# A change to a kernel

A Trainium2 kernel in raw Bass. Each change is traced through the code before it is run; then its result is given, and at the end why.

## The inputs

From the reference program:

~~~python
D_MODEL = 1024
BATCH = 1
SEQ = 128
DEPTH = 2
DEC_BATCH = 1
DEC_SEQ = 512
PAST_LEN = 128
GRID_W = 64
N_HEADS = 16
N_KV_HEADS = 4
HEAD_DIM = D_MODEL // N_HEADS
AXIS_DIM = HEAD_DIM // 2
ROPE_THETA = 10000.0
Q_BLOCK = 128
N_ATTN_LAYERS = (DEPTH + 1) // 2
N_CONV_LAYERS = DEPTH // 2
CONV_W = 3
PEER_HEADS = 8
N_KEYS = 128
N_EXPERTS = N_KEYS * N_KEYS
D_KEY = 256
D_KEY_HALF = D_KEY // 2
PEER_TOPK = 16
TOK_BLOCK = 128
N_MOD = 6
EPS = 1e-6
kernel_name = "hybrid_dit_gqa_shortconv_peer_step"
_drawn_inputs = setup_inputs
def setup_inputs(seed: int = 0) -> dict:
    key = jax.random.key(seed)
    ks = jax.random.split(key, 24)
    f32 = jnp.float32
    D = D_MODEL
    nrm = lambda k, shape, s: jax.random.normal(k, shape, f32) * s
    qkv_cols = (N_HEADS + 2 * N_KV_HEADS) * HEAD_DIM
    return {
        "x_prompt": nrm(ks[0], (BATCH, SEQ, D), 1.0),
        "x_sample": nrm(ks[1], (DEC_BATCH, DEC_SEQ, D), 1.0),
        "cache_k": nrm(ks[2], (DEC_BATCH, N_ATTN_LAYERS, PAST_LEN, N_KV_HEADS, HEAD_DIM), 1.0),
        "cache_v": nrm(ks[3], (DEC_BATCH, N_ATTN_LAYERS, PAST_LEN, N_KV_HEADS, HEAD_DIM), 1.0),
        "c": nrm(ks[4], (DEC_BATCH, D), 1.0),
        "c_ctx": nrm(ks[5], (D,), 1.0),
        "w_ada": nrm(ks[6], (DEPTH, D, N_MOD * D), 0.5 * D ** -0.5),
        "b_ada": nrm(ks[7], (DEPTH, N_MOD * D), 0.02),
        "norm_mix": 1.0 + nrm(ks[8], (DEPTH, D), 0.02),
        "norm_ffn": 1.0 + nrm(ks[9], (DEPTH, D), 0.02),
        "norm_final": 1.0 + nrm(ks[10], (D,), 0.02),
        "w_qkv": nrm(ks[11], (N_ATTN_LAYERS, D, qkv_cols), D ** -0.5),
        "q_gain": 1.0 + nrm(ks[12], (N_ATTN_LAYERS, HEAD_DIM), 0.02),
        "k_gain": 1.0 + nrm(ks[13], (N_ATTN_LAYERS, HEAD_DIM), 0.02),
        "w_o": nrm(ks[14], (N_ATTN_LAYERS, N_HEADS * HEAD_DIM, D), (N_HEADS * HEAD_DIM) ** -0.5),
        "w_bcx": nrm(ks[15], (N_CONV_LAYERS, D, 3 * D), D ** -0.5),
        "conv_w": nrm(ks[16], (N_CONV_LAYERS, CONV_W, D), CONV_W ** -0.5),
        "conv_b": nrm(ks[17], (N_CONV_LAYERS, D), 0.02),
        "w_conv_out": nrm(ks[18], (N_CONV_LAYERS, D, D), D ** -0.5),
        "w_pq": nrm(ks[19], (DEPTH, D, PEER_HEADS * D_KEY), D ** -0.5),
        "sub_keys": nrm(ks[20], (DEPTH, PEER_HEADS, 2, N_KEYS, D_KEY_HALF), D_KEY_HALF ** -0.5),
        "u_exp": nrm(ks[21], (DEPTH, N_EXPERTS, D), D ** -0.5),
        "v_exp": nrm(ks[22], (DEPTH, N_EXPERTS, D), PEER_HEADS ** -0.5),
    }
def setup_inputs(seed=0):
    import zlib
    import numpy as np
    out = dict(_drawn_inputs(seed))
    spreads = {}
    factors = {'cache_k': 5.233,
     'cache_v': 4.45,
     'norm_mix': 2.99,
     'norm_ffn': 4.348,
     'norm_final': 8.329,
     'q_gain': 8.0,
     'k_gain': 2.833,
     'conv_b': 27.588}
    for name, (base, spread) in spreads.items():
        noise = np.random.default_rng([zlib.crc32(name.encode()), seed]).standard_normal(out[name].shape)
        drawn = base * np.exp(spread * noise) if base else spread * noise
        out[name] = __import__('jax').numpy.asarray(drawn.astype(out[name].dtype))
    for name, factor in factors.items():
        out[name] = (out[name] * factor).astype(out[name].dtype)
    return out
~~~

## The kernel

This version passes the check below. Parts that the changes do not touch are left out, as marked.

~~~python
import math
import numpy as np
import concourse.bass as bass
from concourse import mybir
P = 128
ALU = mybir.AluOpType
ACT = mybir.ActivationFunctionType
F32 = mybir.dt.float32
F32R = mybir.dt.float32r
U32 = mybir.dt.uint32
AX_X = mybir.AxisListType.X
D = 1024
DJ = D // P
NS = 512
NP = 128
NT = NS + NP
TT = NT // P
DEPTH = 2
HEADS, KVH, HD = 16, 4, 64
GRID_W = 64
PH, NKEY, TOPK = 8, 128, 16
HC = PH * 2
# ... lines 23 to 25 left out
RAW = 4
NB_E = NKEY
TG = 16
GROUP = 8
N_ADA, N_QKV, N_WO, N_PQ, N_BCX, N_CO = 48, 12, 8, 16, 24, 8
STREAM = [("ada", N_ADA), ("qkv", N_QKV), ("wo", N_WO), ("pq", N_PQ), ("ada1", N_ADA), ("dense0", 2 * NB_E),
          ("bcx", N_BCX), ("co", N_CO), ("pq1", N_PQ), ("dense1", 2 * NB_E)]
RAW_AT, SPLIT_AT, PROJ_AT = {}, {}, {}
_raw = _split = _proj = 0
for _name, _n in STREAM:
    RAW_AT[_name], SPLIT_AT[_name], PROJ_AT[_name] = _raw, _split, _proj
# ... lines 37 to 41 left out
OH_BLOCKS = 16
LEAD, BETWEEN = (12, 20), 12
SEG = [[LEAD[l] + t * (OH_BLOCKS + BETWEEN) for t in range(TT - 1)] for l in range(DEPTH)]
OH_AT = [{SEG[l][t] + j: t * OH_BLOCKS + j for t in range(TT - 1) for j in range(OH_BLOCKS)} for l in range(DEPTH)]
# ... lines 46 to 48 left out
    at = []
# ... lines 50 to 59 left out
C_MEAN, C_HEAD, C_SWAP, C_ID, C_IOTA, C_COS, C_SIN, C_SEL = 0, 128, 256, 384, 512, 640, 1152, 1664
C_ALL = 1672
def hybrid_step(nc, xT, cond, consts, wstream, bada, gains, hgain, convp, kcache, vcache, subk,
                u_exp, v_exp, u_blocks, v_blocks, g_dram, ge_dram, x_dram, yT, k_new, v_new):
    off = [16512]
    def sb(name, shape, dt, at=None):
        size = int(np.prod(shape[1:])) * 4
        if at is None:
            at = off[0]
            off[0] += size
        return nc.alloc_sbuf_tensor_at(name, shape, dt, offset=at), at
    X, at_X = sb("X", [P, DJ, NT], F32)
    H, at_H = sb("H", [P, DJ, NT], F32)
    HH, at_HH = sb("HH", [P, DJ, NT], F32R)
    HL, _ = sb("HL", [P, DJ, NT], F32R)
    BIG, at_BIG = sb("BIG", [P, HC, NT], F32)
    RW, _ = sb("RW", [P, RAW, DJ, P], F32)
    SH, _ = sb("SH", [P, 2, DJ, P], F32R)
    SL, _ = sb("SL", [P, 2, DJ, P], F32R)
    SK, _ = sb("SK", [P, HC, NKEY], F32)
    CO, _ = sb("CO", [P, C_ALL], F32)
    CAND, at_CAND = sb("CAND", [P, PH, TOPK, TOPK], F32)
    WK, at_WK = sb("WK", [P, HC, NKEY], F32)
    HTOK, _ = sb("HTOK", [P, D], F32)
    ACC, _ = sb("ACC", [P, D], F32)
    small, _ = sb("small", [P, 768], F32)
    at_small = [off[0] - 3072]
    def tiny(name, n, dt=F32, shape=None):
        t, _ = sb(name, shape or [P, n], dt, at=at_small[0])
        at_small[0] += 32 * -(-n // 8)
        return t
    CS = tiny("CS", 16, shape=[P, DJ, 2])
    M = tiny("M", 192, shape=[P, DEPTH, N_ADA, 2])
    GS = tiny("GS", 64, shape=[P, DEPTH, 2, DJ, 2])
    BA = tiny("BA", 96, shape=[P, DEPTH, N_ADA])
    GN = tiny("GN", 40, shape=[P, 5, DJ])
    HG = tiny("HG", 10)
    CV = tiny("CV", 32, shape=[P, DJ, 4])
    EP = tiny("EP", 1)
    MX = tiny("MX", 2)
    NB = tiny("NB", 2)
# ... lines 101 to 106 stand in the diff
    IF, _ = sb("IF", [P, HC, TOPK], F32)
    TS, _ = sb("TS", [P, PH, TOPK], F32)
    PO, _ = sb("PO", [P, PH, TOPK], U32)
    AB, _ = sb("AB", [P, 2, PICKS], U32)
    ABF, _ = sb("ABF", [P, 2, PICKS], F32)
    I12, _ = sb("I12", [P, 2, PICKS], F32)
    EI, _ = sb("EI", [P, PICKS], U32)
    G, _ = sb("G", [P, PH, TOPK], F32)
    AA, _ = sb("AA", [P, PICKS], F32)
    WW, _ = sb("WW", [P, PICKS], F32)
    MR, _ = sb("MR", [P, 2, 2 * P], F32)
    CS4, _ = sb("CS4", [P, DJ, 32], F32)
    QB, _ = sb("QB", [P, 2, NT], F32, at=at_CAND)
# ... lines 120 to 126 stand in the diff
    GB = [sb(f"GB{k}", [P, NS // TG, GROUP, TG], F32, at=at)[0] for k, at in enumerate((at_BIG + 16384, at_HH))]
    GL, _ = sb("GL", [P, 4, NS], F32, at=at_BIG + 32768)
    WH, _ = sb("WH", [P, 4, NS], F32R, at=at_CAND)
    WL, _ = sb("WL", [P, 4, NS], F32R, at=at_WK)
    SQ, _ = sb("SQ", [P, 2, NT], F32, at=at_H)
    RN, _ = sb("RN", [P, 2, NT], F32, at=at_H + 2 * NT * 4)
    TR, _ = sb("TR", [P, 2, NS], F32, at=at_H + 4 * NT * 4)
    PR = [sb(f"PR{k}", [P, 2, NT], F32, at=at_H + at * NT * 4)[0] for k, at in enumerate((1, 5))]
# ... lines 135 to 140 stand in the diff
    RR, _ = sb("RR", [P, NT], F32, at=at_CAND + 2560)
    PS = nc.alloc_psum_tensor("PS", [P, 8, 512], F32)
    PSf = PS[:].rearrange("p b n -> p (b n)")
# ... lines 144 to 150 stand in the diff
        return ap.rearrange("p (b n) -> p b n", b=2)
    PIECES = ((NS, NT, 0), (0, NT // 2, 1), (NT // 2, NS, 1))
    MEAN, HEADM, SWAP, ID = (CO[:, c:c + P] for c in (C_MEAN, C_HEAD, C_SWAP, C_ID))
    IOTA = CO[:, C_IOTA:C_IOTA + NKEY]
# ... lines 155 to 157 left out
    sem = nc.alloc_semaphore
    x_in, small_in, const_in, cache_in = sem("x_in"), sem("small_in"), sem("const_in"), sem("cache_in")
    sk_in = sem("sk_in")
    raw_in = [sem(f"raw_in{k}") for k in range(RAW)]
    raw_used = sem("raw_used")
    hi_done = sem("hi_done")
    proj_done = sem("proj_done")
    evac_done = sem("evac_done")
    eps_done, cs_done, mod_done = sem("eps_done"), sem("cs_done"), sem("mod_done")
    row_copied, row_turned = sem("row_copied"), sem("row_turned")
    sq_done, var_done, rt_done, xn_done = sem("sq_done"), sem("var_done"), sem("rt_done"), sem("xn_done")
    h_done, hl_done = sem("h_done"), sem("hl_done")
    hsq_done, hvar_done, hrt_done, hq_done, hrot_done, hrope_done = (
        sem(n) for n in ("hsq_done", "hvar_done", "hrt_done", "hq_done", "hrot_done", "hrope_done"))
    score_done, nb_done, exp_done, p_done, pt_done, ptc_done, pv_done, o_done = (
# ... lines 173 to 179 stand in the diff
    sm_in, sm_out = sem("sm_in"), sem("sm_out")
# ... lines 181 to 184 left out
    a_done, g_done, acc_done, yt_done, peer_done = (
# ... lines 186 to 192 stand in the diff
    gb_in = [sem(f"gb_in{k}") for k in range(2)]
# ... lines 194 to 200 left out
    v_prod = sem("v_prod")
    v_acc = sem("v_acc")
    NORMS = [("mod", 0), ("peer", 0), ("mod", 1), ("peer", 1), ("final", 0)]
    UNITS = [(c, qt) for c in range(DJ) for qt in range(TT)]
# ... lines 205 to 219 stand in the diff
    def _(sp):
# ... lines 221 to 225 left out
        sp.dma_start(CV[:], convp).then_inc(small_in, 16)
        sp.dma_start(X[:], xT).then_inc(x_in, 16)
# ... lines 228 to 239 left out
        def experts(l):
# ... lines 241 to 300 left out
    def _(pool):
# ... lines 302 to 308 left out
        def experts(l):
            s0 = SPLIT_AT[f"dense{l}"]
            def low(r):
                if r < 2 * NB_E:
                    pool.wait_ge(hi_done, s0 + r + 1)
                    nc.gpsimd.tensor_tensor(SL[:, r % 2], RW[:, r % RAW], SH[:, r % 2].bitcast(F32),
                                            ALU.subtract).then_inc(raw_used, 1)
            def gather(table, first, p):
                n = l * 2 * PICKS + first + p
                pool.wait_ge(row_used, n + 1)
                pool.sem_inc(rows_asked)
                nc.gpsimd.indirect_dma_start(
                    ROWS[:, n % RING], None, table[l],
                    bass.IndirectOffsetOnAxis(ap=EI[:, p:p + 1], axis=0)).then_inc(row_in[n % RING], 16)
            low(0)
            for n in range(NB_E):
                low(n + 1)
                if n + 1 == PICK_AT[l][0]:
                    pool.wait_ge(ei_done, l + 1)
                for p in range(PICKS):
                    if PICK_AT[l][p] == n + 1:
                        gather(u_exp, 0, p)
            for n in range(NB_E):
                low(NB_E + n + 1)
                for p in range(PICKS):
                    if VPICK_AT[p] == n + 1:
                        gather(v_exp, PICKS, p)
# ... lines 336 to 342 left out
    def _(pe):
        mm = nc.tensor.matmul
        def modulation(name, first=0, end=N_ADA):
            g0 = RAW_AT[name] // RAW
            n0 = N_ADA // 2 * int(name == "ada1")
            def rows(i, h):
                for k in (2 * h, 2 * h + 1):
                    pe.wait_ge(raw_in[k], i * 16 + 16 * (g0 + 1))
                pe.wait_ge(row_copied, i * 2 + (n0 + h + 1))
                for j in range(DJ):
                    g = j % 4
                    last = mm(PSf[32 * g:32 * g + 32, 2560 + h * 1024:2816 + h * 1024].rearrange(
                        "p (k n) -> p k n", k=2), CS4[:, j], RW[:, 2 * h:2 * h + 2, j], start=(j < 4), stop=(j >= 4))
                last.then_inc(raw_used, 2)
            def turn(i, h):
                pe.wait_ge(row_copied, i * 2 + (n0 + h + 3))
                for k in range(2):
                    last = mm(PSf[:, bass.ds(i * (2 * RAW) + (6 * 512 + 4 * h + 2 * k), 2)],
                              MR[:, h, k * P:(k + 1) * P], SEL, start=True, stop=True)
                last.then_inc(row_turned, 1)
            i0, i1 = first // RAW, end // RAW
            rows(i0, 0)
            rows(i0, 1)
            turn(i0, 0)
            with pe.Fori(i0 + 1, i1) as i:
                rows(i, 0)
                turn(i - 1, 1)
# ... lines 370 to 414 stand in the diff
                pe.wait_ge(hrt_done, c)
            for b in range(2):
                last = mm(PS[:, 4 + b, 0:NT // 2], HEADM, SQ[:, c % 2, b * (NT // 2):(b + 1) * (NT // 2)],
                          start=True, stop=True)
            last.then_inc(hvar_done, 1)
        def swap_axes(c):
            pe.wait_ge(hq_done, c + 1)
# ... lines 422 to 434 stand in the diff
            c, qt = UNITS[n]
            if n > 0:
                pe.wait_ge(exp_done, 2 * n)
            keys = [(0, BIG[:, 8 + c // 4, 0:NS]), (NS, KC[:, c // 4])] if qt < 4 else [(0, BIG[:, 8 + c // 4, NS:NT])]
# ... lines 439 to 454 left out
        def values(n):
# ... lines 456 to 460 left out
            for kt in range(k):
                for half in range(2):
# ... lines 463 to 465 left out
                    elif kt < 4:
                        val = BIG[:, 10 + m, kt * P + a:kt * P + b]
                    else:
                        val = VC[:, m * P + a:m * P + b]
# ... lines 470 to 475 stand in the diff
                scores(n + 1)
            if n > 0:
                values(n - 1)
            turn(n, 0)
# ... lines 480 to 486 stand in the diff
                par = k % 2
                pe.wait_ge(evac_done, 2 + PROJ_AT[name] + k + 1)
                pe.wait_ge(sc_done, 2 + l * HC + k - 1)
                for slot, t in enumerate(SLOT_TILE):
# ... lines 491 to 506 stand in the diff
            last.then_inc(ht_ps, 1)
            if l == 0:
                pe.wait_ge(sc_done, 2 + HC)
                modulation("ada1", 0, N_ADA)
# ... lines 511 to 519 left out
            def quad(g):
                n, par = l * (NS // 4) + g, g % 2
                pe.wait_ge(oh_ready, n + 1)
# ... lines 523 to 529 stand in the diff
                pe.wait_ge(gelu_done, l * NB_E + n + 1)
                for j in range(DJ):
                    for q, (w, a) in enumerate(((SH, HH), (SH, HL), (SL, HH))):
                        last = mm(PS[:, n % 2], w[:, n % 2, j], a[:, j, 0:NS],
                                  start=(j == 0 and q == 0), stop=(j == DJ - 1 and q == 2))
                last.then_inc(a_prod, 1)
            def v_products(i):
                for k in range(4):
                    pe.wait_ge(raw_used, i * 4 + (r0 + NB_E + k + 1))
# ... lines 539 to 556 left out
            with pe.Fori(1, NB_E // 4 - 1) as i:
# ... lines 558 to 596 stand in the diff
                act.wait_ge(mod_done, 2)
            for j in range(DJ):
                act.wait_ge(xn_done, n * DJ + j + 1)
                if n == 4:
                    nc.scalar.activation(H[:, j], H[:, j], ACT.Copy, scale=GN[:, 4, j:j + 1]).then_inc(y_done, 1)
                    continue
                f = n % 2
                for s, (a, b) in enumerate(((NS, NT), (0, NS))):
                    nc.scalar.activation(H[:, j, a:b], H[:, j, a:b], ACT.Identity,
                                         scale=GS[:, n // 2, f, j, s:s + 1],
                                         bias=M[:, n // 2, 3 * f * DJ + j, s:s + 1])
                act.drain()
                nc.scalar.copy(HH[:, j], H[:, j]).then_inc(h_done, 1)
        def copy_rows(name, first=0, end=N_ADA):
            n0 = N_ADA // 2 * int(name == "ada1")
            with act.Fori(first // RAW, end // RAW) as i:
                for h in range(2):
                    act.wait_ge(raw_used, i * RAW + (RAW_AT[name] + 2 * h + 2))
                    act.wait_ge(row_turned, i * 2 + (n0 + h + 1))
                    nc.scalar.copy(MR[:, h], PSf[:, 2560 + h * 1024:2816 + h * 1024]).then_inc(row_copied, 1)
        act.sem_inc(row_copied, 2)
        act.wait_ge(eps_done, 1)
# ... lines 619 to 628 stand in the diff
        act.dma_start(VC[:], vcache).then_inc(cache_in, 16)
        def head_squares(c):
            act.wait_ge(evac_done, 2 + c + 1)
            if c > 1:
                act.wait_ge(hvar_done, c - 1)
            nc.scalar.square(SQ[:, c % 2], BIG[:, c]).then_inc(hsq_done, 1)
        def head_roots(c):
            act.wait_ge(hvar_done, c + 1)
# ... lines 637 to 650 stand in the diff
        def out_high(n):
            c, qt = UNITS[n]
            act.wait_ge(pv_done, n + 1)
            nc.scalar.copy(HH[:, c, qt * P:(qt + 1) * P], PSf[:, 3584:3584 + P]).then_inc(o_done, 1)
# ... lines 655 to 674 left out
                turned(n - 1)
# ... lines 676 to 690 stand in the diff
                scores_out(k)
            act.wait_ge(ht_ps, l + 1)
            nc.scalar.copy(HTOK[:], PSf[:, 1024:2048]).then_inc(ht_done, 1)
# ... lines 694 to 697 left out
            def high(r):
                act.wait_ge(raw_in[r % RAW], 16 * (g0 + r // RAW + 1))
# ... lines 700 to 706 left out
            def gelu(n):
# ... lines 708 to 710 left out
                nc.scalar.activation(GE[:, n % 4], PS[:, n % 2], ACT.Gelu_apprx_tanh).then_inc(gelu_done, 1)
            def layout(g):
# ... lines 713 to 717 left out
                    act.wait_ge(gw_done[tg % 2], 16 * (tg // 2))
# ... lines 719 to 724 stand in the diff
            def picks_out(t):
                act.wait_ge(pick_ps, l * 4 + t + 1)
                nc.scalar.copy(PK[:, t % 2].rearrange("p q t -> p (q t)"), PSf[:, 1024:1024 + 3 * P]).then_inc(pick_done, 1)
            def w_high(n):
                if n < NB_E:
                    act.wait_ge(w_done, l * NB_E + n + 1)
                    if n >= 4:
                        act.wait_ge(v_prod, l * NB_E + n - 3)
                    nc.scalar.copy(WH[:, n % 4], GL[:, n % 4]).then_inc(wh_done, 1)
            high(0)
            for n in range(NB_E):
# ... lines 736 to 739 left out
                    gelu(n - 1)
# ... lines 741 to 746 stand in the diff
                    w_high(n - (NB_E - 2))
            gelu(NB_E - 1)
            for n in range(NB_E):
# ... lines 750 to 752 left out
                if n == 0:
# ... lines 754 to 767 stand in the diff
        act.wait_ge(out_done, 48)
    @block.vector
    def _(dve):
        v = nc.vector
        def modulation(l):
            name = "ada1" if l else "ada"
            dve.wait_ge(row_turned, 2 + N_ADA // 2 * (l + 1))
            v.tensor_tensor(M[:, l], PSf[:, 3072:3072 + 96].rearrange("p (c s) -> p c s", s=2),
                            BA[:, l].unsqueeze(2).to_broadcast([P, N_ADA, 2]), ALU.add)
            dve.drain()
            for f in range(2):
                last = v.scalar_tensor_tensor(GS[:, l, f], M[:, l, (3 * f + 1) * DJ:(3 * f + 2) * DJ], 1.0,
                                              GN[:, 2 * l + f].unsqueeze(2).to_broadcast([P, DJ, 2]), ALU.add, ALU.mult)
            last.then_inc(mod_done, 1)
        def norm(n):
# ... lines 783 to 805 stand in the diff
                if k > 1:
                    dve.wait_ge(sc_ps, l * HC + k - 1)
                v.tensor_copy(halves(QB[:, k % 2]), ps_halves(k % 2)).then_inc(evac_done, 1)
        def gate_scalar(i, k, l, s):
            return M[:, l].rearrange("p c s -> p (c s)")[:, bass.ds(i * (2 * RAW) + (2 * 2 * DJ + 2 * k + s), 1)]
        def residual_out(name, n):
            with dve.Fori(0, n // RAW) as i:
                for k in range(RAW):
                    dve.wait_ge(proj_done, i * RAW + (PROJ_AT[name] + k + 3))
# ... lines 815 to 843 left out
        def route(n, picks_before):
# ... lines 845 to 866 left out
            if n % TT == 1:
                v.scalar_tensor_tensor(EI[:], I12[:, 0], float(NKEY), I12[:, 1], ALU.mult, ALU.add).then_inc(ei_done, 1)
            dve.wait_ge(sm_out, n + 1)
            v.tensor_reduce(Z[:], G[:], AX_X, ALU.add)
            dve.drain()
            v.reciprocal(Z[:], Z[:])
            dve.drain()
            v.tensor_tensor(G[:], G[:], Z[:].unsqueeze(2).to_broadcast([P, PH, TOPK]), ALU.mult)
        def experts(l):
# ... lines 876 to 887 stand in the diff
                n = l * 2 * PICKS + p
                wait_row(n)
                v.tensor_tensor_reduce(ROWS[:, n % RING], ROWS[:, n % RING], HTOK[:], 1.0, 0.0, ALU.mult, ALU.add,
# ... lines 891 to 953 left out
            dve.drain().then_inc(acc_done, 1)
            dve.wait_ge(v_prod, (l + 1) * NB_E)
            dve.wait_ge(x_back, 16 * (l + 1))
            for dj in range(DJ):
                x = X[:, dj, 0:NS]
                v.scalar_tensor_tensor(x, PS[:, dj], M[:, l, 5 * DJ + dj, 1:2], x, ALU.mult, ALU.add).then_inc(v_acc, 1)
# ... lines 960 to 966 stand in the diff
        dve.sem_inc(row_used, RING)
# ... lines 968 to 971 left out
        dve.drain()
# ... lines 973 to 979 stand in the diff
            v.tensor_tensor(BIG[:, c, 0:NS], BIG[:, c, 0:NS], COS, ALU.mult)
            dve.drain()
            v.tensor_tensor(BIG[:, c, 0:NS], BIG[:, c, 0:NS], TR[:, c % 2], ALU.add).then_inc(hrope_done, 1)
        def head_scale(c):
            dve.wait_ge(hrt_done, c + 1)
            v.reciprocal(RN[:, c % 2], RN[:, c % 2])
            dve.drain()
            v.scalar_tensor_tensor(BIG[:, c], BIG[:, c], HG[:, c:c + 1], RN[:, c % 2],
# ... lines 988 to 1002 stand in the diff
            at = slice(qt * P, (qt + 1) * P)
            v.tensor_tensor(HL[:, c, at], PSf[:, 3584:3584 + P], HH[:, c, at].bitcast(F32),
                            ALU.subtract).then_inc(oh_done, 1)
# ... lines 1006 to 1023 left out
        dve.drain().then_inc(act_lo, 1)
        residual_out("wo", N_WO)
        norm(1)
        dve.wait_ge(out_done, 32)
# ... lines 1028 to 1063 stand in the diff
        experts(1)
        norm(4)
# ... lines 1066 to 1084 left out
def kernel(x_prompt, x_sample, cache_k, cache_v, c, c_ctx, w_ada, b_ada, norm_mix, norm_ffn, norm_final,
# ... lines 1086 to 1094 left out
    wo = a["w_o"][0].reshape(HEADS, HD, D)[heads].reshape(D, D)
    bcx = cols(a["w_bcx"][0]).reshape(3, DJ, P, DJ, P)
    bcx = bcx[[1, 2, 0]].transpose(1, 0, 2, 3, 4).reshape(N_BCX, P, DJ, P)
# ... lines 1098 to 1136 left out
~~~

## The check

Each version is built for the chip and then run in the instruction-level simulator with its race detector on. The run must end, and the outputs must be finite and agree with the reference within bounds. A version can fail by a data race, a semaphore race, a deadlock, NaN or inf, wrong values, a read of memory that it has not written, or a refusal by the build. The simulator fills memory that was never written with NaN and refuses most reads of bytes that still belong to an earlier tile.

## Change 1, to the kernel above

~~~diff
--- before.py
+++ after.py
@@ -101,6 +101,7 @@
     RS = tiny("RS", 2)
     RI = tiny("RI", 2)
     Z = tiny("Z", 8)
+    TW = tiny("TW", 1)
     assert at_small[0] <= off[0]
     V16, _ = sb("V16", [P, HC, TOPK], F32)
     I16, _ = sb("I16", [P, HC, TOPK], U32)
@@ -120,7 +121,7 @@
     SC, _ = sb("SC", [P, TT, HC, NKEY], F32, at=at_BIG)
     ROWS, _ = sb("ROWS", [P, RING, D], F32, at=at_BIG)
     GT, _ = sb("GT", [P, 2, NKEY, TG], F32, at=at_X)
-    OH, _ = sb("OH", [P, 2, 4, 2, P], F32, at=at_H)
+    OH, _ = sb("OH", [P, 2, 2, 4, P], F32, at=at_H)
     PK, _ = sb("PK", [P, 2, 3, P], F32, at=at_H + 8192)
     GE, _ = sb("GE", [P, 4, NS], F32, at=at_H + 8192 + 3072)
     EQ, _ = sb("EQ", [P, PICKS, TOPK], F32, at=at_WK)
@@ -135,6 +136,9 @@
     PT, _ = sb("PT", [P, 2, NT], F32, at=at_H + 3 * NT * 4)
     KC, _ = sb("KC", [P, 2, P], F32, at=at_CAND)
     VC, _ = sb("VC", [P, 2 * P], F32, at=at_CAND + 1024)
+    SQR, _ = sb("SQR", [P, 3, NT], F32, at=at_WK)
+    HH2, _ = sb("HH2", [P, DJ, NT], F32R, at=at_BIG + DJ * NT * 4)
+    HL2, _ = sb("HL2", [P, DJ, NT], F32R, at=at_H)
     GC, _ = sb("GC", [P, NT], F32, at=at_WK)
     UU, _ = sb("UU", [P, NT], F32, at=at_WK + 2560)
     CC, _ = sb("CC", [P, NT], F32, at=at_CAND)
@@ -144,7 +148,7 @@
     def ps_pair(par):
         return PSf[:, par * 1024:par * 1024 + NT]
     def at_var(n):
-        return 2048 if n else 0
+        return 2048 if n % 2 else 0
     def ps_halves(par):
         return PS[:, 2 * par:2 * par + 2, 0:NT // 2]
     def halves(ap):
@@ -173,7 +177,8 @@
         sem(n) for n in ("score_done", "nb_done", "exp_done", "p_done", "pt_done",
                          "ptc_done", "pv_done", "o_done"))
     oh_done = sem("oh_done")
-    act_hi, act_lo = sem("act_hi"), sem("act_lo")
+    act_lo, conv_hi, conv_lo = sem("act_lo"), sem("conv_hi"), sem("conv_lo")
+    vt_ps, vt_done = sem("vt_ps"), sem("vt_done")
     sc_ps, sc_done = sem("sc_ps"), sem("sc_done")
     x_saved, x_back = sem("x_saved"), sem("x_back")
     ht_ps, ht_done = sem("ht_ps"), sem("ht_done")
@@ -186,7 +191,7 @@
         sem(n) for n in ("a_done", "g_done", "acc_done", "yt_done", "peer_done"))
     y_done, out_done = sem("y_done"), sem("out_done")
     pick_ready, pick_ps, pick_done = sem("pick_ready"), sem("pick_ps"), sem("pick_done")
-    oh_ready = sem("oh_ready")
+    oh_eq, oh_ready = sem("oh_eq"), sem("oh_ready")
     gq_done = sem("gq_done")
     gt_done = sem("gt_done")
     gw_done = [sem(f"gw_done{k}") for k in range(2)]
@@ -205,15 +210,11 @@
     def key_tiles(n):
         return 5 if UNITS[n][1] < 4 else 1
     TURNED = [sum(3 if key_tiles(b) > 1 else 2 for b in range(n + 1)) for n in range(len(UNITS))]
-    def wait_x(eng, n):
-        if n == 0:
-            eng.wait_ge(x_in, 16)
-        elif n in (1, 3):
-            last = PROJ_AT["pq"] if n == 1 else PROJ_AT["pq1"]
-            eng.wait_ge(evac_done, 2 + last)
-        else:
-            eng.wait_ge(peer_done, n // 2)
-            eng.wait_ge(v_acc, (n // 2) * DJ)
+    NORM_STEPS = [0]
+    for _n in range(5):
+        NORM_STEPS.append(NORM_STEPS[-1] + DJ + int(_n in (2, 4)))
+    def squares_of(n, j):
+        return SQR[:, j % 3] if n else H[:, j]
     block_cm = nc.Block()
     block = block_cm.__enter__()
     @block.sync
@@ -370,45 +371,61 @@
                 rows(i, 1)
                 turn(i, 0)
             turn(i1 - 1, 1)
-        def variance(n):
+        def variance(n, j):
+            pe.wait_ge(sq_done, NORM_STEPS[n] + j + 1)
+            at, sq = at_var(n), squares_of(n, j)
+            last = mm(PSf[:, at:at + NS], MEAN, sq[:, 0:NS], start=(j == 0), stop=(j == DJ - 1))
+            if n not in (2, 4):
+                last = mm(PSf[:, at + NS:at + NT], MEAN, sq[:, NS:NT], start=(j == 0), stop=(j == DJ - 1))
+            last.then_inc(var_done, 1)
+        def variance_prompt(n):
+            pe.wait_ge(sq_done, NORM_STEPS[n + 1])
             for j in range(DJ):
-                pe.wait_ge(sq_done, n * DJ + j + 1)
-                mm(PSf[:, at_var(n):at_var(n) + NS], MEAN, H[:, j, 0:NS], start=(j == 0), stop=(j == DJ - 1))
-                last = mm(PSf[:, at_var(n) + NS:at_var(n) + NT], MEAN, H[:, j, NS:NT], start=(j == 0), stop=(j == DJ - 1))
+                last = mm(PSf[:, NS:NT], MEAN, H[:, j, NS:NT], start=(j == 0), stop=(j == DJ - 1))
             last.then_inc(var_done, 1)
-        def chunk_product(k):
+        def chunk_product(k, hi=HH, lo=HL):
             for j in range(DJ):
-                for n, (w, a) in enumerate(((SH, HH), (SH, HL), (SL, HH))):
+                for n, (w, a) in enumerate(((SH, hi), (SH, lo), (SL, hi))):
                     st, sp_ = (j == 0 and n == 0), (j == DJ - 1 and n == 2)
                     for b in range(2):
                         last = mm(PS[:, 2 * (k % 2) + b, 0:NT // 2], w[:, k % 2, j],
                                   a[:, j, b * (NT // 2):(b + 1) * (NT // 2)], start=st, stop=sp_)
             return last
-        def chunk_product_tokens(k):
-            for t in range(TT):
-                for j in range(DJ):
-                    for n, (w, a) in enumerate(((SH, HH), (SH, HL), (SL, HH))):
-                        last = mm(PSf[:, (k % 2) * 1024 + t * P:(k % 2) * 1024 + (t + 1) * P],
-                                  a[:, j, t * P:(t + 1) * P], w[:, k % 2, j],
-                                  start=(j == 0 and n == 0), stop=(j == DJ - 1 and n == 2))
-            return last
+        def first_products(name, ready, base, hi=HH, lo=HL):
+            for k in range(2):
+                wait_chunk(PROJ_AT[name], RAW_AT[name], k)
+            for j in range(DJ):
+                pe.wait_ge(ready, base + j + 1)
+                for k in range(2):
+                    for n, (w, a) in enumerate(((SH, hi), (SH, lo), (SL, hi))):
+                        st, sp_ = (j == 0 and n == 0), (j == DJ - 1 and n == 2)
+                        for b in range(2):
+                            last = mm(PS[:, 2 * k + b, 0:NT // 2], w[:, k, j],
+                                      a[:, j, b * (NT // 2):(b + 1) * (NT // 2)], start=st, stop=sp_)
+                    if j == DJ - 1:
+                        last.then_inc(proj_done, 1)
         def wait_chunk(s, raw, k):
             pe.wait_ge(raw_used, raw + k + 1)
             pe.wait_ge(evac_done, s + k + 1)
-        def project(name, n):
-            with pe.Fori(0, n // RAW) as i:
-                for k in range(RAW):
-                    wait_chunk(i * RAW + PROJ_AT[name], i * RAW + RAW_AT[name], k)
-                    chunk_product(k).then_inc(proj_done, 1)
+        def project(name, first, n, hi=HH, lo=HL, norm=None):
+            for k in range(first, n):
+                wait_chunk(PROJ_AT[name], RAW_AT[name], k)
+                chunk_product(k, hi, lo).then_inc(proj_done, 1)
+                if norm is not None and k >= 2:
+                    variance(norm, k - 2)
+            if norm is not None:
+                variance(norm, DJ - 2)
+                variance(norm, DJ - 1)
         pe.sem_inc(proj_done, 2)
         pe.sem_inc(gq_done, 2)
         pe.sem_inc(row_turned, 2)
         pe.wait_ge(const_in, 16)
         pe.wait_ge(cs_done, 1)
         modulation("ada", 0, 8)
-        variance(0)
+        for j in range(DJ):
+            variance(0, j)
         modulation("ada", 8, N_ADA)
-        pe.wait_ge(hl_done, DJ)
+        first_products("qkv", hl_done, 0)
         def head_mean(c):
             pe.wait_ge(hsq_done, c + 1)
             if c > 0:
@@ -422,13 +439,22 @@
             if c > 1:
                 pe.wait_ge(hrope_done, c - 1)
             mm(PS[:, 6 + c % 2], SWAP, BIG[:, c, 0:NS], start=True, stop=True).then_inc(hrot_done, 1)
-        for k in range(N_QKV):
-            wait_chunk(PROJ_AT["qkv"], RAW_AT["qkv"], k)
-            (chunk_product if k < 10 else chunk_product_tokens)(k).then_inc(proj_done, 1)
-            if 1 <= k < 11:
+        def turn_values(m):
+            pe.wait_ge(evac_done, 2 + 10 + m + 1)
+            for t in range(TT):
+                last = nc.tensor.transpose(PSf[:, m * 1024 + t * P:m * 1024 + (t + 1) * P],
+                                           BIG[:, 12 + m, t * P:(t + 1) * P], ID)
+            last.then_inc(vt_ps, 1)
+        for k in range(1, N_QKV):
+            if k > 1:
+                wait_chunk(PROJ_AT["qkv"], RAW_AT["qkv"], k)
+                chunk_product(k).then_inc(proj_done, 1)
+            if k < 11:
                 head_mean(k - 1)
             if k >= 2:
                 swap_axes(k - 2)
+        turn_values(0)
+        turn_values(1)
         pe.wait_ge(hrope_done, 10)
         pe.wait_ge(cache_in, 32)
         def scores(n):
@@ -470,6 +496,7 @@
                     last = mm(PSf[a:b, 3584:3584 + P], val, PT[:, half, kt * P:(kt + 1) * P],
                               start=(kt == 0), stop=(kt == k - 1))
             last.then_inc(pv_done, 1)
+        pe.wait_ge(vt_done, 2)
         scores(0)
         for n in range(len(UNITS)):
             if n + 1 < len(UNITS):
@@ -480,7 +507,7 @@
             turn(n, 1)
         values(len(UNITS) - 1)
         pe.wait_ge(act_lo, 1)
-        project("wo", N_WO)
+        project("wo", 0, N_WO, norm=1)
         def project_scores(l, name):
             pe.wait_ge(sk_in, 16 * (l + 1))
             def scores_of(k):
@@ -491,16 +518,14 @@
                     at = 2048 + par * 1024 + slot * P
                     last = mm(PSf[:, at:at + P], QB[:, par, t * P:(t + 1) * P], SK[:, k], start=True, stop=True)
                 last.then_inc(sc_ps, 1)
-            for k in range(N_PQ):
-                pe.wait_ge(raw_used, RAW_AT[name] + k + 1)
-                pe.wait_ge(evac_done, PROJ_AT[name] + k + 1)
+            first_products(name, hl_done, DJ * (2 * l + 1))
+            scores_of(0)
+            for k in range(2, N_PQ):
+                wait_chunk(PROJ_AT[name], RAW_AT[name], k)
                 chunk_product(k).then_inc(proj_done, 1)
-                if k > 0:
-                    scores_of(k - 1)
+                scores_of(k - 1)
             scores_of(N_PQ - 1)
         def experts(l, name):
-            variance(2 * l + 1)
-            pe.wait_ge(hl_done, DJ * (2 * l + 2))
             project_scores(l, name)
             for j in range(DJ):
                 last = nc.tensor.transpose(PSf[:, 1024 + j * P:1024 + (j + 1) * P], H[:, j, NS:NT], ID)
@@ -523,7 +548,7 @@
                 pe.wait_ge(gt_done, n + 1)
                 for q in range(4):
                     at = 3072 + par * 512 + q * P
-                    last = mm(PSf[:, at:at + P], OH[:, par, q, 0], OH[:, par, q, 1], start=True, stop=True)
+                    last = mm(PSf[:, at:at + P], OH[:, par, 0, q], OH[:, par, 1, q], start=True, stop=True)
                 last.then_inc(gq_done, 1)
             def u_product(n):
                 pe.wait_ge(raw_used, r0 + n + 1)
@@ -558,39 +583,58 @@
                 v_products(i)
             v_products(NB_E // 4 - 1)
             pe.wait_ge(acc_done, l + 1)
-            pe.wait_ge(v_acc, l * DJ + 2)
+            pe.wait_ge(v_acc, l * DJ + 4)
             for j in range(DJ):
-                last = nc.tensor.transpose(PSf[:, j * P:(j + 1) * P], ACC[:, j * P:(j + 1) * P], ID)
+                last = nc.tensor.transpose(PSf[:, 1024 + j * P:1024 + (j + 1) * P], ACC[:, j * P:(j + 1) * P], ID)
             last.then_inc(yt_done, 1)
+            for j in range(DJ):
+                variance(2 * l + 2, j)
+            variance_prompt(2 * l + 2)
         experts(0, "pq")
-        variance(2)
-        pe.wait_ge(hl_done, 3 * DJ)
-        project("bcx", N_BCX)
-        pe.wait_ge(act_lo, 2)
-        project("co", N_CO)
+        first_products("bcx", hl_done, 2 * DJ)
+        project("bcx", 2, N_BCX)
+        first_products("co", conv_lo, 0, HH2, HL2)
+        project("co", 2, N_CO, HH2, HL2, norm=3)
         experts(1, "pq1")
-        variance(4)
     @block.scalar
     def _(act):
         def split_high(name, g, k, s):
             act.wait_ge(raw_in[k], g * 16 + 16)
             act.wait_ge(proj_done, s + 1)
             nc.scalar.copy(SH[:, k % 2], RW[:, k]).then_inc(hi_done, 1)
-        def split_all(name, n):
-            with act.Fori(0, n // RAW) as i:
-                for k in range(RAW):
-                    split_high(name, i + RAW_AT[name] // RAW, k, i * RAW + (PROJ_AT[name] + k))
-        def squares(n):
-            wait_x(act, n)
-            for j in range(DJ):
-                nc.scalar.square(H[:, j], X[:, j]).then_inc(sq_done, 1)
+        def split_chunk(name, k):
+            split_high(name, RAW_AT[name] // RAW + k // RAW, k % RAW, PROJ_AT[name] + k)
+        def square(n, j):
+            if n > 0 and j > 2:
+                act.wait_ge(var_done, NORM_STEPS[n] + j - 2)
+            if n == 0:
+                act.wait_ge(x_in, 16)
+            elif n in (1, 3):
+                act.wait_ge(evac_done, 2 + PROJ_AT["wo" if n == 1 else "co"] + j + 1)
+            else:
+                act.wait_ge(v_acc, (n // 2 - 1) * DJ + j + 1)
+            w = NS if n in (2, 4) else NT
+            nc.scalar.square(squares_of(n, j)[:, 0:w], X[:, j, 0:w]).then_inc(sq_done, 1)
+        def square_prompt(n):
+            act.wait_ge(peer_done, n // 2)
+            nc.scalar.square(H[:, :, NS:NT], X[:, :, NS:NT]).then_inc(sq_done, 1)
+        def load_root():
+            nc.scalar.activation(TW[:], EP[:], ACT.Sqrt)
         def root(n):
-            act.wait_ge(var_done, n + 1)
+            act.wait_ge(var_done, NORM_STEPS[n + 1])
             nc.scalar.activation(RR[:], PSf[:, at_var(n):at_var(n) + NT], ACT.Sqrt, bias=EP[:]).then_inc(rt_done, 1)
+        def residual(name, norm, following):
+            for k in range(2 if name == "co" else 0, DJ):
+                split_chunk(name, k)
+                if k >= 2:
+                    square(norm, k - 2)
+            load_root()
+            split_chunk(following, 0)
+            square(norm, DJ - 2)
+            split_chunk(following, 1)
+            square(norm, DJ - 1)
+            root(norm)
         def norm(n):
-            if n > 0:
-                squares(n)
-                root(n)
             if n == 0:
                 act.wait_ge(mod_done, 1)
             if n == 2:
@@ -619,10 +663,13 @@
         act.wait_ge(small_in, 16 * 5)
         nc.scalar.activation(CS4[:, :, 0:2], CS[:], ACT.Silu).then_inc(cs_done, 1)
         act.dma_start(SK[:], subk[0]).then_inc(sk_in, 16)
-        squares(0)
+        for j in range(DJ):
+            square(0, j)
         copy_rows("ada", 0, 8)
         root(0)
         copy_rows("ada", 8, N_ADA)
+        split_chunk("qkv", 0)
+        split_chunk("qkv", 1)
         norm(0)
         act.wait_ge(hl_done, DJ)
         act.dma_start(KC[:], kcache).then_inc(cache_in, 16)
@@ -637,14 +684,14 @@
             if c > 1:
                 act.wait_ge(hq_done, c - 1)
             nc.scalar.activation(halves(RN[:, c % 2]), ps_halves(2), ACT.Sqrt, bias=EP[:]).then_inc(hrt_done, 1)
-        for k in range(N_QKV):
-            split_high("qkv", RAW_AT["qkv"] // RAW + k // RAW, k % RAW, PROJ_AT["qkv"] + k)
+        for k in range(2, N_QKV):
+            split_chunk("qkv", k)
             if 3 <= k < 13:
                 head_roots(k - 3)
             if 2 <= k < 12:
                 head_squares(k - 2)
         head_roots(9)
-        act.wait_ge(evac_done, 2 + N_QKV)
+        act.wait_ge(vt_done, 2)
         act.dma_start(v_new, BIG[:, 10:12, NS:NT]).then_inc(out_done, 16)
         act.wait_ge(hrope_done, 10)
         act.dma_start(k_new, BIG[:, 8:10, NS:NT]).then_inc(out_done, 16)
@@ -676,15 +723,15 @@
         out_high(len(UNITS) - 2)
         turned(len(UNITS) - 1)
         out_high(len(UNITS) - 1)
-        split_all("wo", N_WO)
+        residual("wo", 1, "pq")
         def experts(l, name):
             norm(2 * l + 1)
             def scores_out(k):
                 act.wait_ge(sc_ps, l * HC + k + 1)
                 at = 2048 + (k % 2) * 1024
                 nc.scalar.copy(SC[:, :, k], PSf[:, at:at + NT].rearrange("p (s n) -> p s n", n=NKEY)).then_inc(sc_done, 1)
-            for k in range(N_PQ):
-                split_high(name, RAW_AT[name] // RAW + k // RAW, k % RAW, PROJ_AT[name] + k)
+            for k in range(2, N_PQ):
+                split_chunk(name, k)
                 if k > 2:
                     scores_out(k - 3)
             for k in range(N_PQ - 3, N_PQ):
@@ -719,6 +766,12 @@
                 out = GT[:, tg % 2, :, (g % 4) * 4:(g % 4) * 4 + 4].rearrange("p i t -> p t i")
                 at = 3072 + (g % 2) * 512
                 nc.scalar.copy(out, PSf[:, at:at + 512].rearrange("p (t i) -> p t i", t=4)).then_inc(gt_done, 1)
+            def gates(g):
+                act.wait_ge(oh_eq, l * (NS // 4) + g + 1)
+                for q in range(4):
+                    t, oh = (g % 32) * 4 + q, OH[:, g % 2, 1, q]
+                    last = nc.scalar.activation(oh, oh, ACT.Copy, scale=PK[:, (g // 32) % 2, 2, t:t + 1])
+                last.then_inc(oh_ready, 1)
             def softmax(slot):
                 act.wait_ge(sm_in, l * TT + slot + 1)
                 nc.scalar.activation(G[:], G[:], ACT.Exp).then_inc(sm_out, 1)
@@ -741,6 +794,9 @@
                 if n - 1 in OH_AT[l]:
                     layout(2 * OH_AT[l][n - 1])
                     layout(2 * OH_AT[l][n - 1] + 1)
+                if n in OH_AT[l]:
+                    gates(2 * OH_AT[l][n])
+                    gates(2 * OH_AT[l][n] + 1)
                 if n in EXP_AT[l]:
                     softmax(EXP_AT[l][n])
                 if n >= NB_E - 2:
@@ -754,14 +810,32 @@
                     act.wait_ge(a_done, l + 1)
                     nc.scalar.activation(AA[:], AA[:], ACT.Gelu_apprx_tanh).then_inc(g_done, 1)
         experts(0, "pq")
+        act.wait_ge(v_prod, NB_E)
+        split_chunk("bcx", 0)
+        split_chunk("bcx", 1)
+        for j in range(DJ):
+            square(2, j)
+        load_root()
+        square_prompt(2)
+        root(2)
         norm(2)
-        split_all("bcx", N_BCX)
-        act.wait_ge(evac_done, 2 + PROJ_AT["co"])
+        def conv_high(j):
+            act.wait_ge(evac_done, 2 + PROJ_AT["bcx"] + 3 * j + 3)
+            nc.scalar.copy(HH2[:, j], BIG[:, j]).then_inc(conv_hi, 1)
+        for q in range(2, N_BCX):
+            split_chunk("bcx", q)
+            if q % 3 == 1 and q > 1:
+                conv_high(q // 3 - 1)
+        split_chunk("co", 0)
+        split_chunk("co", 1)
+        conv_high(DJ - 1)
+        residual("co", 3, "pq1")
+        experts(1, "pq1")
         for j in range(DJ):
-            last = nc.scalar.copy(HH[:, j], BIG[:, j])
-        last.then_inc(act_hi, 1)
-        split_all("co", N_CO)
-        experts(1, "pq1")
+            square(4, j)
+        load_root()
+        square_prompt(4)
+        root(4)
         norm(4)
         act.wait_ge(y_done, DJ)
         act.dma_start(yT, H[:]).then_inc(out_done, 16)
@@ -783,23 +857,22 @@
             dve.wait_ge(rt_done, n + 1)
             v.reciprocal(RR[:], RR[:])
             dve.drain()
-            for j in range(DJ):
+            def scaled(j):
                 v.tensor_tensor(H[:, j], X[:, j], RR[:], ALU.mult).then_inc(xn_done, 1)
+            def low(j):
+                dve.wait_ge(h_done, n * DJ + j + 1)
+                v.tensor_tensor(HL[:, j], H[:, j], HH[:, j].bitcast(F32), ALU.subtract).then_inc(hl_done, 1)
+            first = DJ if n in (0, 4) else 2
+            for j in range(first):
+                scaled(j)
             if n == 4:
                 return
+            if n == 0:
+                modulation(0)
             for j in range(DJ):
-                dve.wait_ge(h_done, (n if n < 4 else 0) * DJ + j + 1)
-                v.tensor_tensor(HL[:, j], H[:, j], HH[:, j].bitcast(F32), ALU.subtract).then_inc(hl_done, 1)
-        def norm_first():
-            dve.wait_ge(rt_done, 1)
-            v.reciprocal(RR[:], RR[:])
-            dve.drain()
-            for j in range(DJ):
-                v.tensor_tensor(H[:, j], X[:, j], RR[:], ALU.mult).then_inc(xn_done, 1)
-            modulation(0)
-            for j in range(DJ):
-                dve.wait_ge(h_done, j + 1)
-                v.tensor_tensor(HL[:, j], H[:, j], HH[:, j].bitcast(F32), ALU.subtract).then_inc(hl_done, 1)
+                if j + first < DJ:
+                    scaled(j + first)
+                low(j)
         def queries_out(l, name):
             for k in range(N_PQ):
                 dve.wait_ge(proj_done, PROJ_AT[name] + k + 3)
@@ -876,12 +949,10 @@
             def one_hots(g):
                 n, par, pk = l * (NS // 4) + g, g % 2, PK[:, (g // 32) % 2]
                 dve.wait_ge(gq_done, n + 1)
-                for q in range(4):
-                    t = (g % 32) * 4 + q
-                    v.tensor_scalar(OH[:, par, q, 0], IOTA, pk[:, 0, t:t + 1], None, ALU.is_equal)
-                    last = v.tensor_scalar(OH[:, par, q, 1], IOTA, pk[:, 1, t:t + 1], pk[:, 2, t:t + 1],
-                                           ALU.is_equal, ALU.mult)
-                last.then_inc(oh_ready, 1)
+                t = (g % 32) * 4
+                shape = [P, 2, 4, P]
+                v.tensor_tensor(OH[:, par], IOTA.unsqueeze(1).unsqueeze(1).to_broadcast(shape),
+                                pk[:, 0:2, t:t + 4].unsqueeze(3).to_broadcast(shape), ALU.is_equal).then_inc(oh_eq, 1)
             def wait_row(n):
                 dve.wait_ge(row_in[n % RING], 16 * (n // RING + 1))
             def u_pick(p):
@@ -960,7 +1031,7 @@
             dve.wait_ge(yt_done, l + 1)
             for j in range(DJ):
                 x = X[:, j, NS:NT]
-                last = v.scalar_tensor_tensor(x, PSf[:, j * P:(j + 1) * P],
+                last = v.scalar_tensor_tensor(x, PSf[:, 1024 + j * P:1024 + (j + 1) * P],
                                               M[:, l, 5 * DJ + j, 0:1], x, ALU.mult, ALU.add)
             last.then_inc(peer_done, 1)
         dve.sem_inc(evac_done, 2)
@@ -973,7 +1044,7 @@
         v.memset(EP[:], EPS).then_inc(eps_done, 1)
         dve.wait_ge(small_in, 16 * 5)
         v.tensor_scalar(HG[:, 0:8], HG[:, 0:8], HD ** -0.5, None, ALU.mult)
-        norm_first()
+        norm(0)
         def head_rope(c):
             dve.wait_ge(hrot_done, c + 1)
             v.tensor_tensor(TR[:, c % 2], PS[:, 6 + c % 2], SIN, ALU.mult)
@@ -988,15 +1059,16 @@
                                    ALU.mult, ALU.mult).then_inc(hq_done, 1)
         for k in range(N_QKV):
             dve.wait_ge(proj_done, PROJ_AT["qkv"] + k + 3)
-            if k < 10:
-                v.tensor_copy(halves(BIG[:, k]), ps_halves(k % 2)).then_inc(evac_done, 1)
-            else:
-                v.tensor_copy(BIG[:, k], ps_pair(k % 2)).then_inc(evac_done, 1)
+            to = k if k < 10 else k + 2
+            v.tensor_copy(halves(BIG[:, to]), ps_halves(k % 2)).then_inc(evac_done, 1)
             if k >= 3:
                 head_rope(k - 3)
             if 1 <= k < 11:
                 head_scale(k - 1)
         head_rope(9)
+        for m in range(2):
+            dve.wait_ge(vt_ps, m + 1)
+            v.tensor_copy(BIG[:, 10 + m], ps_pair(m)).then_inc(vt_done, 1)
         def out_low(n):
             c, qt = UNITS[n]
             dve.wait_ge(o_done, n + 1)
@@ -1028,36 +1100,33 @@
         queries_out(0, "pq")
         experts(0)
         norm(2)
-        with dve.Fori(0, 2) as i:
-            for q in range(12):
-                jl, part = q // 3, q % 3
-                dve.wait_ge(proj_done, i * 12 + (PROJ_AT["bcx"] + q + 3))
-                ps = ps_halves(q % 2)
-                cv = CV[:].rearrange("p j t -> p (j t)")
-                def tap(n):
-                    return cv[:, bass.ds(i * 16 + (jl * 4 + n), 1)]
-                if part == 0:
-                    v.tensor_copy(halves(GC[:]), ps).then_inc(evac_done, 1)
-                    dve.drain()
-                elif part == 1:
-                    v.tensor_tensor(halves(UU[:]), halves(GC[:]), ps, ALU.mult).then_inc(evac_done, 1)
-                    dve.drain()
-                    v.tensor_scalar(CC[:], UU[:], tap(1), tap(3), ALU.mult, ALU.add)
-                    dve.drain()
-                    for a, b in ((0, NS), (NS, NT)):
-                        v.scalar_tensor_tensor(CC[:, a + 1:b], UU[:, a:b - 1], tap(0), CC[:, a + 1:b], ALU.mult, ALU.add)
-                    dve.drain()
-                    for a, b in ((0, NS), (NS, NT)):
-                        v.scalar_tensor_tensor(CC[:, a:b - 1], UU[:, a + 1:b], tap(2), CC[:, a:b - 1], ALU.mult, ALU.add)
-                    dve.drain()
-                else:
-                    v.tensor_tensor(halves(BIG[:, bass.ds(i * 4 + jl, 1)].rearrange("p o n -> p (o n)")),
-                                    halves(CC[:]), ps, ALU.mult).then_inc(evac_done, 1)
-                    dve.drain()
-        dve.wait_ge(act_hi, 1)
-        for j in range(DJ):
-            last = v.tensor_tensor(HL[:, j], BIG[:, j], HH[:, j].bitcast(F32), ALU.subtract)
-        last.then_inc(act_lo, 1)
+        def conv_low(j):
+            dve.wait_ge(conv_hi, j + 1)
+            v.tensor_tensor(HL2[:, j], BIG[:, j], HH2[:, j].bitcast(F32), ALU.subtract).then_inc(conv_lo, 1)
+        for q in range(N_BCX):
+            j, part = q // 3, q % 3
+            dve.wait_ge(proj_done, PROJ_AT["bcx"] + q + 3)
+            ps = ps_halves(q % 2)
+            if part == 0:
+                v.tensor_copy(halves(GC[:]), ps).then_inc(evac_done, 1)
+                dve.drain()
+            elif part == 1:
+                v.tensor_tensor(halves(UU[:]), halves(GC[:]), ps, ALU.mult).then_inc(evac_done, 1)
+                dve.drain()
+                v.tensor_scalar(CC[:], UU[:], CV[:, j, 1:2], CV[:, j, 3:4], ALU.mult, ALU.add)
+                dve.drain()
+                for a, b in ((0, NS), (NS, NT)):
+                    v.scalar_tensor_tensor(CC[:, a + 1:b], UU[:, a:b - 1], CV[:, j, 0:1], CC[:, a + 1:b], ALU.mult, ALU.add)
+                dve.drain()
+                for a, b in ((0, NS), (NS, NT)):
+                    v.scalar_tensor_tensor(CC[:, a:b - 1], UU[:, a + 1:b], CV[:, j, 2:3], CC[:, a:b - 1], ALU.mult, ALU.add)
+                dve.drain()
+                if j > 0:
+                    conv_low(j - 1)
+            else:
+                v.tensor_tensor(halves(BIG[:, j]), halves(CC[:]), ps, ALU.mult).then_inc(evac_done, 1)
+                dve.drain()
+        conv_low(DJ - 1)
         residual_out("co", N_CO)
         norm(3)
         queries_out(1, "pq1")
~~~

### Trace

1. Hunks in diff order.
- `TW`: one more tiny tensor. `OH` becomes [P, 2 par, 2 side, 4 q, P]. `SQR` sits at WK, `HH2` at BIG+20480, `HL2` at H.
- `at_var` goes by parity. Semaphores: `act_hi` goes; `conv_hi`, `conv_lo`, `vt_ps`, `vt_done`, `oh_eq` come. `wait_x` is replaced by `NORM_STEPS` and `squares_of`.
- PE: variance per j, `variance_prompt`, `first_products`, unrolled `project`, `turn_values`, `quad` operands, ACC transposes moved to PSf 1024.
- ACT: `square`, `residual`, early splits, `gates`, `conv_high`.
- DVE: pipelined norm, one-hots in one instruction, values copied twice, unrolled conv.

2. Space and aliases. The tiny tensors sum to 512 words with TW, under 768. SQR is 3*640*4 = 7680 bytes inside WK's 8192. HH2 is 20480 bytes, ending at 40960, BIG's end. HL2 has H's size. OH stays 8192, so PK at H+8192 is untouched. Nothing overruns.

3. NORM_STEPS = 0, 8, 16, 25, 33, 42. Norm 2 gives eight `sq_done` plus one prompt increment, 17 to 25; `variance_prompt(2)` waits 25 and gives the ninth `var_done`; `root(2)` waits 25. Does SQR get overwritten early? `square(n, j)` for j > 2 waits `NORM_STEPS[n] + j - 2`, which is variance j-3 finished, the earlier user of slot j % 3. Closed.

4. Values. Chunk 10 is evacuated to BIG[12], raising evac_done to 13, which `turn_values(0)` awaits; chunk 11 gives 14. Five transposes fill PSf m*1024 to +640, banks 2m and 2m+1, whose contents those evacuations have read. DVE copies `ps_pair(m)` to BIG[10+m]. Tile t holds [token, column], the layout `values` and `v_new` read. `scores(0)` follows `pe.wait_ge(vt_done, 2)`, and the `v_new` DMA waits the same count.

5. Startup of qkv. Could the early splits block? ACT splits chunks 0 and 1 on proj_done 1 and 2, met by `pe.sem_inc(proj_done, 2)`. `first_products` waits hl_done j+1 and evac 1 and 2. At k=2 ACT splits chunk 2 on proj_done 3, then squares head 0 on evac 3; PE's `head_mean(0)` at k=1 needs only that. At k=11 PE swaps head 9 after `head_scale(9)`, which needs `head_roots(9)`, issued after the ACT loop with hvar 10 already given at PE's k=10. No cycle.

6. The wo loop with norm 1. PE at k=2: product 2, then variance(1,0) waits sq_done 9. ACT at k=2 splits chunk 2 first, then `square(1,0)` waits evac_done 2+12+1 = 15, DVE's residual 0. At k=7: product 7, variance(1,5), both fed before ACT leaves its loop. Then split pq 0 waits proj_done 21 (wo 6), square 6, split pq 1 waits 22 (wo 7), square 7. SH slots are free at those counts. Variance is in banks 4 and 5, projections in 0 to 3. The body of `residual_out` is left out; its per-chunk evac_done is taken as following the X update.

7. `root(1)` waits var_done 16, behind every wo product on PE, and matmuls complete in program order by the Trainium skill's TensorE page. So HH, HL and H are free when norm 1 rewrites them. DVE's norm runs scaled(0), scaled(1), then scaled(j+2), low(j); at j=6 and 7 only low. h_done n*8+j+1 depends on xn_done already issued two ahead. For n=0 all eight precede `modulation(0)`, which ACT's norm needs for mod_done.

8. Scores. `first_products("pq")` does chunks 0 and 1, `scores_of(0)` waits evac_done 2+20+1, the loop starts at 2. DVE at k=2 waits sc_ps 1, met. At k=3 ACT splits before scores_out(0), which scores_of(2) needs as sc_done 3. Closed.

9. One-hots. The inputs broadcast to [P,2,4,128]: IOTA with steps 0,0,1 and pk picks with last step 0; three free dims, a form the Trainium skill gives for tensor_tensor as three 3-D patterns. Both operands start at partition 0. Side 0 compares pk 0, side 1 compares pk 1. `gates(g)` waits oh_eq l*128+g+1, scales side 1 in place by pk 2 on ACT, and raises oh_ready on the fourth. PE's quad reads both sides after that; side 0 is ordered through oh_eq. DVE's next write to the par waits gq_done.

10. Can gates deadlock? At slot n ACT runs layouts of slot n-1, then gates of slot n. DVE's one_hots(g) needs quad g-2, whose gates and layouts precede in ACT's order. The DVE and PE slot order is left out; a cycle could come, for example, from DVE's slot-n one-hots standing behind an ACT step later than gates(n), and no printed line shows that. PK rewriting by picks_out is behind its wait on pick_ps.

11. End of dense. Transposes go to banks 2 and 3, and v_acc l*8+4 says DVE has read banks 0 to 3. variance(2, j) writes bank 0, its squares waiting v_acc j+1. The prompt part writes bank 1 after peer_done. DVE's prompt update reads 1024 onward, matching. SQR overlaps WL, whose PE reads finished before v_acc (v_prod full). The bcx splits wait v_prod NB_E, so SH is no longer in use. No engine waits for squares before giving peer_done.

12. Conv. Chunk q=4: DVE evacuates, then conv_low(0) waits conv_hi 1; ACT issues conv_high(0) after split 4, which waits product 2, and evac of chunk 2. At q=22 the same holds for j=6. Last: split co 0 waits proj_done 61 (bcx 22), co 1 waits 62 (bcx 23), then conv_high(7), conv_low(7). PE's co waits evac 61 and 62, then conv_lo j+1. HL2 overlays H after norm 2's last low, with the conv loop's `dve.drain()` between, and with ACT's H reads behind h_done. HH2 overlays GL and GB, unused by then. square(3,0) writes WK only after co 0's evacuation, past GC and UU.

13. H as HL2 is read by co products until product 7; scaled for norm 3 follows rt_done, after variance(3,7). Norm 4 mirrors norm 2 with v_acc 8+j+1 and var_done 42; y_done still counts eight.

14. Weighing: no printed line leads to a failure. The riskiest new access is HL2 over H with norm 3's rewrite, closed by `variance(norm, DJ - 1)` standing behind the last product and `root` waiting its count. The remaining doubt is the unprinted slot order in the dense loop. The forecast is a pass.

Verdict before the run: it passes the check (chance of passing: 77 in 100).

### Result

The version passed the check. It also gave the right result on a Trainium2 chip.

## Why change 1 passed

A near version failed with a data race:

~~~text
PsumBankConflict: PSUM bank conflict (core 0): PE WRITE(PS) and the earlier DVE READ(PS) both use PSUM bank 0, partitions 0-31, and nothing orders them: the earlier instruction is DVE instruction #86 and engine PE is only synchronized with DVE instructions through #85.
Prior Instruction I-27916 : DVE TensorCopy wait:S[vt_ps]>=1 out=[dt.float32@BIG_53_set+6400:[[10240, 128], [1, 640]]] in=[dt.float32@PS_set:[[4096, 128], [1, 640]]]  update:S[vt_done]++1
[cut]
~~~

From that version to this one:

~~~diff
--- before.py
+++ after.py
@@ -497,6 +497,6 @@
                               start=(kt == 0), stop=(kt == k - 1))
             last.then_inc(pv_done, 1)
+        pe.wait_ge(vt_done, 2)
         scores(0)
-        pe.wait_ge(vt_done, 2)
         for n in range(len(UNITS)):
             if n + 1 < len(UNITS):
~~~

The place that could most easily have broken is the handover from the value transposes to attention. `turn_values(0)` fills 640 fp32 columns from column 0 of `PSf`, banks 0 and 1. DVE reads them with `v.tensor_copy(BIG[:, 10 + m], ps_pair(m)).then_inc(vt_done, 1)`. The line `pe.wait_ge(vt_done, 2)` standing before `scores(0)` orders every later PE write behind both copies.

The near version put that wait after `scores(0)`. Its message names a DVE `TensorCopy` waiting on `vt_ps` >= 1, updating `vt_done` and writing `BIG` at element 6400, which is 10 * 640, so it is the m = 0 copy. A PE write to bank 0 is unordered against it, because PE is synchronised only through DVE instruction #85 and this copy is #86. The printed part of the message does not name the PE instruction; it must belong to `scores(0)`, the only call that the edit moved ahead of the wait, since the PE code before that call is the same in the version that passed. The destination lines of `scores` are left out.

The message states the rule: PE and DVE used one bank with nothing ordering them. The Trainium skill's PSUM page agrees, since two engines on one bank and quadrant collide without arbitration. The later reads of `BIG[:, 10 + m]` by `values` kept their wait in the near version.

The trace in hindsight. The forecast was right. Step 4 decided the exposed place: it put the transposes in banks 2m and 2m+1 and recorded that `scores(0)` follows `pe.wait_ge(vt_done, 2)`. It tied that wait to the layout of the values and did not ask which banks `scores(0)` writes, which is the hazard the near run shows. Step 14 ranked HL2 over H as riskiest instead. Step 6 rested on the left-out body of `residual_out`, and step 10 on the left-out slot order of DVE and PE in the dense loop. The pass settles both for the simulated schedule, and the right result on the chip agrees with it.

To carry over. When a change sends a result through PSUM banks that a later stage also writes, check that the wait on the evacuating copy stands before that stage's first matmul into those banks, and not only before the first use of the copied data.
